# A change to a kernel

A Trainium2 kernel in Tile. Each change is traced through the code before it is run; then its result is given, and at the end why.

## The inputs

From the reference program:

~~~python
D_MODEL = 1024
BATCH = 1
SEQ = 512
DEPTH = 2
HEAD_DIM = 64
GRID_W = 64
BLOCK = 128
NA_HEADS = 8
NA_ROW_K = 8
NA_COL_K = 16
SW_Q_HEADS = 8
SW_KV_HEADS = 2
SW_WINDOW = 128
DIFF_HEADS = 4
N_BRANCH = 3
BRANCH_W = 512
D_FF = 2816
ROPE_THETA = 10000.0
EPS = 1e-6
NEG = -1e30
A_W = NA_HEADS * HEAD_DIM
B_QW = SW_Q_HEADS * HEAD_DIM
B_KVW = SW_KV_HEADS * HEAD_DIM
C_QKW = 2 * DIFF_HEADS * HEAD_DIM
C_VW = DIFF_HEADS * 2 * HEAD_DIM
SPLIT_SIZES = (A_W, A_W, A_W, B_QW, B_KVW, B_KVW, C_QKW, C_QKW, C_VW, N_BRANCH * D_MODEL)
IN_COLS = sum(SPLIT_SIZES)
DEPTH_2 = 1
N_META = 16
NEG_INF = -1e30
SWA_WINDOW = 128
SWA_Q_HEADS = 8
SWA_KV_HEADS = 2
SWA_GROUP = SWA_Q_HEADS // SWA_KV_HEADS
FOX_HEADS = 8
LRU_WIDTH = D_MODEL // 2
LRU_BLOCKS = 8
LRU_BLOCK_DIM = LRU_WIDTH // LRU_BLOCKS
CONV_WIDTH = 4
LRU_C = 8.0
REL_BUCKETS = 32
REL_MAX_DIST = 128
D_FF_2 = ((-(-8 * D_MODEL // 3)) + 255) // 256 * 256
IN_COLS_2 = sum(SPLIT_SIZES_2)
_drawn_inputs = setup_inputs
def setup_inputs(seed=0):
    out = dict(first_inputs(seed))
    for name, value in second_inputs(seed + 1).items():
        if name != "x":
            out[name + "_2"] = value
    return out
def setup_inputs(seed=0):
    import zlib
    import numpy as np
    out = dict(_drawn_inputs(seed))
    spreads = {}
    factors = {'sw_sink': 8.0,
     'rel_bias_table_2': 3.363,
     'norm_mix_2': 4.657,
     'swa_sinks_2': 200.0,
     'conv_b_2': 3.486,
     'lru_b_r_2': 32.579,
     'lru_b_i_2': 8.0,
     'norm_ffn_2': 7.299}
    for name, (base, spread) in spreads.items():
        noise = np.random.default_rng([zlib.crc32(name.encode()), seed]).standard_normal(out[name].shape)
        drawn = base * np.exp(spread * noise) if base else spread * noise
        out[name] = __import__('jax').numpy.asarray(drawn.astype(out[name].dtype))
    for name, factor in factors.items():
        out[name] = (out[name] * factor).astype(out[name].dtype)
    return out
~~~

## The kernel

This version passes the check below. Parts that the changes do not touch are left out, as marked.

~~~python
import math
from contextlib import ExitStack
import numpy as np
import concourse.bass as bass
import concourse.tile as tile
from concourse import mybir
from concourse.masks import make_identity
from concourse._compat import with_exitstack
F32 = mybir.dt.float32
F32R = mybir.dt.float32r
I32 = mybir.dt.int32
AF = mybir.ActivationFunctionType
ALU = mybir.AluOpType
PSUM = bass.MemoryType.PSUM
P = 128
D = 1024
KD = D // P
NX = 512
NM = 16
T = NX + NM
FF = 2816
NF = FF // P
FH = NF // 2
# ... lines 24 to 27 left out
FULL1 = [(NM, T)]
HALF1 = [(NM, 272), (272, T)]
HALF2 = [(0, 272), (272, T)]
BLK = [(0, 16), (16, 144), (144, 272), (272, 400), (400, 528)]
C_QA, C_KA, C_VA, C_QB, C_KB, C_VB, C_QC, C_KC, C_VC, C_GL = (
    0, 512, 1024, 1536, 2048, 2176, 2304, 2816, 3328, 3840)
E_QA, E_KA, E_VA, E_QF, E_KF, E_VF, E_FL, E_XC, E_YC, E_GL = (
# ... lines 35 to 66 left out
def net(ctx: ExitStack, tc: tile.TileContext, A: dict, out: bass.AP):
    nc = tc.nc
    V, S, G, TE = nc.vector, nc.scalar, nc.gpsimd, nc.tensor
    def cols(ap, a, b):
        return ap[:, a:b]
    cp = ctx.enter_context(tc.tile_pool(name="const", bufs=1))
    act = ctx.enter_context(tc.tile_pool(name="act", bufs=1))
    rp = ctx.enter_context(tc.tile_pool(name="raw", bufs=2))
    wp = ctx.enter_context(tc.tile_pool(name="wgt", bufs=3))
    tp = ctx.enter_context(tc.tile_pool(name="tmp", bufs=2))
# ... lines 77 to 79 left out
    pv_ = ctx.enter_context(tc.tile_pool(name="pv", bufs=1, space=PSUM))
    def mbank():
        return pm.tile([P, 512], F32, tag="m", name="m")
    def abank():
        return pa.tile([P, 512], F32, tag="a", name="a")
    def tbank():
        return pt.tile([P, 512], F32, tag="t", name="t")
    def obank():
        return pv_.tile([P, 512], F32, tag="o", name="o")
    ident = cp.tile([P, P], F32, name="ident")
    make_identity(nc, ident)
    ones = cp.tile([P, P], F32, name="ones")
# ... lines 92 to 101 left out
    def tq(tag, bufs=None):
        return tp.tile([P, 272], F32, tag=tag, name=tag, bufs=bufs)
# ... lines 104 to 108 left out
    braw = tp.tile([P, 512], F32, tag="big", name="braw", bufs=2)
# ... lines 110 to 125 left out
    for name, src in (
# ... lines 127 to 131 left out
        ("lru_b_i", A["lru_b_i_2"][0].rearrange("(c p) -> c p", p=P)),
        ("lam", A["lru_lambda_2"][0].rearrange("(c p) -> c p", p=P)),
    ):
        BI[name] = r
        r = rows(braw, r, src)
    nb = r
    for b in range(2, 4):
        nc.sync.dma_start(xt[b], A["x"][0, b * P:(b + 1) * P, :])
    gt = cp.tile([P, ng], F32, name="gt")
    bt = cp.tile([P, nb], F32, name="bt")
    for src, dst, n in ((graw, gt, ng), (braw, bt, nb)):
        ps = tbank()
        TE.transpose(ps[:, :n], src[:n, :P], ident[:n, :n])
        V.tensor_copy(dst, ps[:, :n])
    gh = cp.tile([P, 32], F32, name="gh")
    GH = {"ffn1_post_g": 0, "ffn2_post_g": 16}
    for name, o in GH.items():
        V.tensor_scalar_mul(gh[:, o:o + 16], gt[:, GI[name]:GI[name] + 16], 0.5)
    bgh = cp.tile([P, 48], F32, name="bgh")
    V.tensor_scalar_mul(bgh, bt[:, BI["b_gate"]:BI["b_gate"] + 48], 0.5)
    def gain(name, l, m):
        return gt[:, GI[name] + 8 * l + m:GI[name] + 8 * l + m + 1]
# ... lines 154 to 174 stand in the diff
            col = r[:, c:c + 1]
            TE.matmul(ps[:, a:b], bass.AP(r.tensor, col.offset, [list(col.ap[0]), [0, P]]),
                      ident[:b - a, :b - a], start=True, stop=True)
        return ps[:, :chunks[-1][1]]
# ... lines 179 to 199 stand in the diff
            for j in range(2):
                for i in range(2):
                    m, b = 2 * m2 + j, (s[0] - NM) // P + i
                    TE.transpose(ps[:, (2 * j + i) * P:(2 * j + i + 1) * P], xt[b][:, m * P:(m + 1) * P], ident)
# ... lines 204 to 213 stand in the diff
    me_ = cp.tile([P, 256], F32, name="me_")
    ms_ = cp.tile([P, 384], F32, name="ms_")
    for dst, nm in ((cos, "c_cos"), (sin, "c_sin"), (mm_, "c_mm"), (me_, "c_me"), (ms_, "c_ms")):
        nc.sync.dma_start(dst, A[nm])
    lamt = cp.tile([P, 4], F32, name="lamt")
    lamv = [lamt[:, l:l + 1] for l in range(2)]
    sinkn = cp.tile([P, 48], F32, name="sinkn")
    bcast = lambda ap, off, n: bass.AP(ap.tensor, ap.offset + off, [[0, P], [1, n]])
    for l in range(2):
        nc.sync.dma_start(sinkn[:, 24 + 8 * l:32 + 8 * l], bcast(A["sw_sink"], 8 * l, 8))
    nc.sync.dma_start(sinkn[:, 40:48], bcast(A["swa_sinks_2"], 0, 8))
    V.tensor_scalar_mul(sinkn[:, 0:24], sinkn[:, 24:48], -1.0)
    subg = cp.tile([P, 2], F32, name="subg")
    for l in range(2):
        li = 0.8 - 0.6 * math.exp(-0.3 * l)
        lt = tp.tile([P, 512], F32, tag="big", name="lt", bufs=2)
        for j, nm in enumerate(("diff_lambda_q1", "diff_lambda_k1", "diff_lambda_q2", "diff_lambda_k2")):
            nc.sync.dma_start(lt[:, 64 * j:64 * j + 64], bcast(A[nm], 64 * l, 64))
        e = tp.tile([P, 2], F32, tag="le", name="le", bufs=1)
        for j in range(2):
            V.tensor_mul(lt[:, 128 * j:128 * j + 64], lt[:, 128 * j:128 * j + 64], lt[:, 128 * j + 64:128 * j + 128])
            V.tensor_reduce(e[:, j:j + 1], lt[:, 128 * j:128 * j + 64], axis=mybir.AxisListType.X, op=ALU.add)
# ... lines 236 to 239 left out
    def load(src):
        k, n = src.shape[0] // P, src.shape[1]
        raw = rp.tile([P, 2048], F32, tag="raw", name="raw")[:, :k * n].rearrange("p (k n) -> p k n", k=k)
        nc.sync.dma_start(raw, src.rearrange("(k p) n -> p k n", p=P))
        return raw
    def halve(hi, lo, raw):
        S.copy(hi, raw)
        V.tensor_sub(lo, raw, hi.bitcast(F32))
    def wtile(k, n=P, pool=None, tag="w", size=1024, bufs=None):
        pool = pool or wp
        return tuple(pool.tile([P, size], F32R, tag=tag + x, name=tag + x, bufs=bufs)[:, :k * n]
                     .rearrange("p (k n) -> p k n", k=k) for x in "hl")
    def split(raw, into=None):
        k, n = raw.shape[1:]
        out_ = []
        for hi, lo in into or [wtile(k, n)]:
            kk = hi.shape[1]
            halve(hi, lo, raw[:, len(out_):len(out_) + kk])
            out_ += [(hi[:, i], lo[:, i]) for i in range(kk)]
        return out_
    def spare(i, k):
        c = HALF1[1][0] + i * P
        return uh[:, :k, c:c + P], ul[:, :k, c:c + P]
    def uop(k, s):
        return uh[:, k, s[0]:s[1]], ul[:, k, s[0]:s[1]]
    def mm3(ps, w, x, ks, first=True, last=True):
        for i, k in enumerate(ks):
            hi, lo = w[i]
# ... lines 268 to 309 stand in the diff
                    for i, (k0, k1) in enumerate(kc):
                        r0 = (fh * FH + k0) * P
                        raw = load(cols(w_dn[r0:(fh * FH + k1) * P, :], ms[0] * P, (ms[1] + 1) * P))
                        for j, m in enumerate(ms):
                            into = spare(i, k1 - k0) if fh == 1 and m == 5 else wtile(k1 - k0, P, fp, "d", 768, 5)
                            W[m, k0] = split(raw[:, :, j * P:(j + 1) * P], [into])
                    groups = [(s, m) for m in ms for s in segs]
                    if fh == 1 and ms[0] == 4:
                        groups = [(s, 4) for s in segs]
                    if fh == 1 and ms[0] == 6:
                        groups = [(s, m) for s in halves for m in (6, 7, 5)]
                    for s, m in groups:
                        ps = mbank()[:, :s[1] - s[0]]
                        for k0, k1 in kc:
                            mm3(ps, W[m, k0], lambda k: (hh[:, k, s[0]:s[1]], hl[:, k, s[0]:s[1]]),
                                range(k0, k1), k0 == 0, k1 == FH)
                        (evac if fh else partial)(m, s, ps)
                        if fh == 1 and m == 5:
                            finish(s)
    def over_halves(s, halves):
        return [(i, hs) for i, hs in enumerate(halves) if hs[0] >= s[0] and hs[1] <= s[1]]
    def merge_unit(n, mp, w_in, gl0, w_br, br_rows, ops, segs, gbias, done):
        rg = load(cols(w_in, gl0 + n * D + mp * 256, gl0 + n * D + mp * 256 + 256))
        rbr = rp.tile([P, 2048], F32, tag="raw", name="rawb")[:, :1024].rearrange("p (k n) -> p k n", k=4)
# ... lines 334 to 341 left out
        for j in range(2):
            m = 2 * mp + j
            js = slice(j * P, (j + 1) * P)
            wg, wb = split(rg[:, :, js]), split(rbr[:, :, js])
            for s in segs:
                nn = s[1] - s[0]
                pg, pb = mbank()[:, :nn], mbank()[:, :nn]
                mm3(pg, wg, lambda k: uop(k, s), range(KD))
                mm3(pb, wb, lambda k: ops(k, s), range(4))
                t = tp.tile([P, 512], F32, tag="big", name="gt_", bufs=2)[:, :nn]
# ... lines 352 to 358 left out
    def out_proj(w_out, mh, ml, off, segs, halves, evac, finish):
# ... lines 360 to 366 left out
        W = {}
# ... lines 368 to 377 left out
        for s in halves:
            for m in (5, 6, 7, 3, 4):
                ps = mbank()[:, :s[1] - s[0]]
                mm3(ps, W[m], lambda k: op(k, s), range(KD))
                evac(m, s, ps)
            finish(s)
    def mix1(l, evac, finish):
        w_in = A["w_in"][l]
        with ExitStack() as st:
            mp_ = st.enter_context(tc.tile_pool(name="mix", bufs=1))
            tl = lambda nm, dt=F32: mp_.tile([P, NX], dt, name=nm, tag=nm)
            xq = [tl("xq%d" % i) for i in range(4)]
            xk = [tl("xk%d" % i) for i in range(4)]
            sq_ = [tl("sq%d" % i) for i in range(4)]
# ... lines 392 to 394 left out
            vs = mp_.tile([P, 4, P], F32, name="vs", tag="vs")
            def work(tag, bufs=3):
                return mp_.tile([P, 512], F32, tag=tag, name=tag, bufs=bufs)
            def wslot():
                return yslot("w", 0, 4)[:, :NX]
# ... lines 400 to 449 stand in the diff
                    hd = 2 * hp + e
                    pe = slice(64 * e, 64 * e + 64)
                    rt = yslot("rt", 4, 2)
                    rpb = A["na_rpb"]
                    for rr in range(8):
                        nc.sync.dma_start(
                            rt[16 * rr:16 * rr + 16, :249],
                            bass.AP(rpb.tensor, rpb.offset + PAD + (16 - l * 8 - hd) * RPB - 256 - (7 - rr) * 31,
# ... lines 458 to 460 left out
                    vm = bass.AP(rt.tensor, base.offset + 248, [list(base.ap[0]), [-16, 2], [-31, 8], [-1, 16]])
                    ve = bass.AP(rt.tensor, base.offset + 240, [list(base.ap[0]), [0, 2], [-31, 8], [-1, 16]])
                    v4 = lambda ap: ap.rearrange("p (j r c) -> p j r c", j=2, r=8)
                    G.tensor_sub(v4(bm[:, :256]), v4(mm_), vm)
                    G.tensor_sub(v4(bm[:, 256:512]), v4(me_), ve)
                    prs = [work("P", 4), work("P", 4)]
                    nm, sm = small("nm"), small("sm")
                    for g in range(4):
                        ps = abank()[:, :256]
                        kv = xk[hp][pe, :]
# ... lines 471 to 481 left out
                    for g2 in range(2):
# ... lines 483 to 491 left out
                        for i in range(2):
                            g = 2 * g2 + i
                            for c in range(2):
                                vt = (0, 3)[c] if g == 0 else g - 1 + c
                                TE.matmul(po[pe, g * P:(g + 1) * P], vn[:, vt, hd * 64:hd * 64 + 64],
                                          ptt[:, (2 * i + c) * P:(2 * i + c + 1) * P], start=c == 0, stop=c == 1)
                mid = lambda ap: ap.rearrange("p (r c) -> p r c", c=64)[:, :, 8:56].rearrange("p r (m i) -> p m r i", m=3)
                edge = lambda ap: ap.rearrange("p (r e i) -> p r e i", r=8, i=8)[:, :, 0::7, :]
                oh, ol = tl("xq%d" % hp, F32R), tl("xk%d" % hp, F32R)
                outs["a", hp] = oh, ol
                for pv, fv in ((po[:, P:].rearrange("p (m r i) -> p m r i", m=3, r=8), mid),
                               (po[:, :P].rearrange("p (r e i) -> p r e i", r=8, e=2), edge)):
                    S.copy(fv(oh), pv)
                    V.tensor_sub(fv(ol), pv, fv(oh.bitcast(F32)))
            def rope(ps, dst, by):
                a, b = wslot(), wslot()
                V.tensor_mul(a, ps, by)
                for q in range(4):
                    nc.sync.dma_start(b[32 * q:32 * q + 32, :], a[32 * (q ^ 1):32 * (q ^ 1) + 32, :])
                G.tensor_mul(b, b, sin)
                V.tensor_mul(a, a, cos)
                V.tensor_add(dst, a, b)
            for hp in range(4):
                na_pair(hp)
            for pr in range(2):
                raw = rp.tile([P, 2048], F32, tag="raw", name="raw").rearrange("p (k n) -> p k n", k=KD)
                for j in range(2):
                    for b in range(2):
# ... lines 520 to 527 stand in the diff
                    vt = wslot()
                    V.tensor_mul(vt, ps, rb[:, NM:])
                    to_tokens(vt, vs)
            project(load(cols(w_in, C_KB, C_KB + 256)), ev_kv)
            def sw_pair(jp):
                po = obank()
                for e in range(2):
                    hd = jp + 4 * e
                    pe = slice(64 * e, 64 * e + 64)
                    nm, sm = small("nm"), small("sm")
                    for n in range(4):
                        k0, k1 = max(0, n - 1), min(4, n + 2)
                        w = (k1 - k0) * P
                        ps = abank()[:, :w]
                        TE.matmul(ps, sq_[jp][pe, n * P:(n + 1) * P], sk[pe, k0 * P:k1 * P], start=True, stop=True)
# ... lines 543 to 545 left out
                        sink = sinkn[:, 8 * l + hd:8 * l + hd + 1]
                        V.tensor_copy(px[:, w:], sink)
                        V.tensor_tensor_reduce(out=pp, in0=ps, in1=ms_[:, mo:mo + w], scale=1.0, scalar=sink,
                                               op0=ALU.add, op1=ALU.min, accum_out=nm[:, n:n + 1])
# ... lines 550 to 553 left out
                        ps = tbank()
                        for c in range(k1 - k0):
                            TE.transpose(ps[:, c * P:(c + 1) * P], pp[:, c * P:(c + 1) * P], ident)
                        ptt = work("pt", 3)
                        S.copy(ptt[:, :w], ps[:, :w])
                        for c in range(k1 - k0):
                            TE.matmul(po[pe, n * P:(n + 1) * P], vs[:, k0 + c, 64 * e:64 * e + 64],
                                      ptt[:, c * P:(c + 1) * P], start=c == 0, stop=c == k1 - k0 - 1)
                oh, ol = tl("sq%d" % jp, F32R), tl("so%d" % jp, F32R)
                outs["b", jp] = oh, ol
                S.copy(oh, po)
                V.tensor_sub(ol, po, oh.bitcast(F32))
            for jp in range(4):
                sw_pair(jp)
            dq = [tl("dq%d" % i) for i in range(4)]
# ... lines 569 to 579 stand in the diff
                project(raw, ev)
            def diff_head(hd):
                po = obank()
                for n in range(4):
                    prs = [work("P", 4), work("P", 4)]
                    nm, sm = small("nm"), small("sm")
                    for t in range(2):
                        pe = slice(64 * t, 64 * t + 64)
                        ps = abank()
                        TE.matmul(ps, dq[hd][pe, n * P:(n + 1) * P], dk[hd][pe, :], start=True, stop=True)
# ... lines 590 to 595 left out
                    V.scalar_tensor_tensor(pr_, pr_, sm[:, 0:1], prs[1], ALU.mult, ALU.subtract)
                    ps = tbank()
                    for c in range(4):
                        TE.transpose(ps[:, c * P:(c + 1) * P], pr_[:, c * P:(c + 1) * P], ident)
                    ptt = work("pt", 3)
                    S.copy(ptt, ps)
                    for c in range(4):
                        TE.matmul(po[:, n * P:(n + 1) * P], vn[:, c, hd * P:(hd + 1) * P], ptt[:, c * P:(c + 1) * P],
                                  start=c == 0, stop=c == 3)
                dq[hd], dk[hd] = tl("dq%d" % hd), tl("dk%d" % hd)
                V.tensor_copy(dq[hd], po)
                S.activation(dk[hd], po, AF.Square)
            for hd in range(4):
# ... lines 609 to 615 stand in the diff
                outs["c", hd] = oh, ol
                S.copy(oh, rr)
                V.tensor_sub(ol, rr, oh.bitcast(F32))
            gb = lambda n, m: bgh[:, 24 * l + 8 * n + m:24 * l + 8 * n + m + 1]
            mk = lambda b: (lambda k, s: tuple(o[:, s[0] - NM:s[1] - NM] for o in outs[b, k]))
            for n, (ops, br, done) in enumerate(((mk("a"), None, "first"), (mk("b"), "gqa", ""), (mk("c"), None, ""))):
                for mp in range(4):
                    merge_unit(n, mp, w_in, C_GL, A["w_branch"][l, n], br, ops, FULL1, gb, done)
            mh = [tl("%s%d" % (t, i), F32R) for t in ("xq", "xk") for i in range(4)]
            ml = [tl("%s%d" % (t, i), F32R) for t in ("sq", "so") for i in range(4)]
            out_proj(A["w_out"][l], mh, ml, NM, FULL1, HALF1, evac, finish)
    def log_sigmoid(x, shape, tag):
# ... lines 628 to 631 left out
        S.activation(a, a, AF.Tanh, scale=1.0 / 16)
        V.tensor_scalar(b, a, -1.0, 1.0, ALU.mult, ALU.add)
# ... lines 634 to 636 left out
        for _ in range(3):
# ... lines 638 to 648 left out
        V.scalar_tensor_tensor(x, c, -2.0, a, ALU.mult, ALU.add)
    def mix2(evac, finish):
        w_in = A["w_in_2"][0]
        with ExitStack() as st:
            mp_ = st.enter_context(tc.tile_pool(name="mix2", bufs=1))
            tl = lambda nm, dt=F32: mp_.tile([P, T], dt, name=nm, tag=nm)
            outs = {}
            xc = [tl("xc%d" % i) for i in range(4)]
# ... lines 657 to 660 left out
            ak = tl("ak")
            vf = mp_.tile([P, 5, NX], F32, name="vf", tag="vf")
            va = mp_.tile([P, 5, P], F32, name="va", tag="va")
            def work(tag, bufs=3, n=T):
                return mp_.tile([P, n], F32, tag=tag, name=tag, bufs=bufs)
# ... lines 666 to 681 stand in the diff
                for b in range(4):
                    a0, a1 = BLK[b + 1]
                    TE.transpose(ps[:, b * P:(b + 1) * P], src[:, a0:a1], ident)
                V.tensor_copy(dst[:, 1:, :], ps.rearrange("p (b f) -> p b f", b=4))
                ps = tbank()
                TE.transpose(ps[:NM, :P], src[:, :NM], ident)
# ... lines 688 to 695 stand in the diff
            project(load(cols(w_in, E_FL, E_FL + 8)),
                    lambda j, ps, s: V.tensor_mul(cum[:8, s[0]:s[1]], ps, rb[:8, s[0]:s[1]]))
            V.tensor_scalar_add(cum[:8, :], cum[:8, :], fb[:8, 0:1])
            lsg = small("lsg", 4, 1)
            V.tensor_copy(lsg, bt[:, BI["lam"]:BI["lam"] + 4])
            log_sigmoid(lsg, (P, 4), "lsa")
            V.tensor_scalar_mul(lsg, lsg, -4.0)
            for c in range(4):
                x3 = yslot("l0", 0, 1)
                V.tensor_scalar(x3, xc[c], bias("conv_w", 12 + c), bias("conv_b", c), ALU.mult, ALU.add)
                for d in range(1, 4):
                    V.scalar_tensor_tensor(x3[:, d:], xc[c][:, :T - d], bias("conv_w", 4 * (3 - d) + c), x3[:, d:],
                                           ALU.mult, ALU.add)
                gates = []
                for nm_, wn, bn in ((1, "lru_w_r_2", "lru_b_r"), (2, "lru_w_i_2", "lru_b_i")):
                    bd = mp_.tile([P, P], F32, tag="bd", name="bd", bufs=1)
                    V.memset(bd, 0.0)
                    for e in range(2):
                        nc.sync.dma_start(bd[64 * e:64 * e + 64, 64 * e:64 * e + 64], A[wn][0, 2 * c + e])
                    g_ = yslot("l%d" % nm_, nm_, 1)
                    for s in HALF2:
# ... lines 717 to 720 left out
                rg, ig = gates
# ... lines 722 to 745 left out
            for pr in range(2):
# ... lines 747 to 751 left out
                def ev(j, ps, s):
                    if s[0] == 0:
                        vts[j] = yslot("vt", 4, 2)
                    V.tensor_mul(vts[j][:, s[0]:s[1]], ps, rb[:, s[0]:s[1]])
                    if s[1] == T:
                        to_tokens(vts[j], vf[:, :, (2 * pr + j) * P:(2 * pr + j + 1) * P])
                project(raw, ev)
            for pr in range(2):
                raw = rp.tile([P, 2048], F32, tag="raw", name="raw").rearrange("p (k n) -> p k n", k=KD)
# ... lines 761 to 767 left out
            def ev_kv(j, ps, s):
                if j == 0:
                    V.tensor_mul(ak[:, s[0]:s[1]], ps, rb[:, s[0]:s[1]])
                    return
                if s[0] == 0:
                    vts[0] = yslot("vt", 4, 2)
                V.tensor_mul(vts[0][:, s[0]:s[1]], ps, rb[:, s[0]:s[1]])
                if s[1] == T:
                    to_tokens(vts[0], va)
# ... lines 777 to 787 left out
            def fox_pair(hp):
                po = obank()
                o0 = small("o0", NM, 2)
                for e in range(2):
                    hd = 2 * hp + e
                    hs = slice(hd * 64, hd * 64 + 64)
# ... lines 794 to 801 left out
                    for n, (a0, a1) in enumerate(BLK):
# ... lines 803 to 807 left out
                        parts = [(0, a0, cb[:q, :a0]), (a0, a1, cd)] if n else [(0, a1, cd)]
# ... lines 809 to 815 left out
                        for i, (b0, b1, by) in enumerate(parts):
                            src = ps2[:, :P] if wide and i else ps[:q, b0:b1]
# ... lines 818 to 831 left out
                        ps, c0 = (tbank(), 0) if wide else (ps, n * P)
                        TE.transpose(ps[:NM, c0:c0 + q], pr_[:q, :NM], ident[:q, :q])
                        S.copy(ptt[:NM, :q], ps[:NM, c0:c0 + q])
                        dst = po[pe, a0 - NM:a1 - NM] if n else abank()[pe, :NM]
# ... lines 836 to 847 left out
            def swa_pair(jp):
                po = obank()
                o0 = small("o0", NM, 2)
                for e in range(2):
                    hd = jp + 4 * e
# ... lines 853 to 857 left out
                    for n, (a0, a1) in enumerate(BLK):
# ... lines 859 to 873 left out
                        dst = po[pe, a0 - NM:a1 - NM] if n else abank()[pe, :NM]
# ... lines 875 to 883 left out
                        for i, b in enumerate(blks):
                            kk = BLK[b][1] - BLK[b][0]
                            if n <= 1:
                                S.copy(ptt[:kk, i * P:i * P + q], ps[:kk, i * P:i * P + q])
                            TE.matmul(dst, va[:kk, b, 64 * e:64 * e + 64], ptt[:kk, i * P:i * P + q],
                                      start=i == 0, stop=i == len(blks) - 1)
                        if n == 0:
                            S.copy(o0[pe, :], dst)
                oh, ol = tl("aq%d" % jp, F32R), ao[:, jp, :]
                outs["a", jp] = oh, ol
                for pv, a0, a1 in ((o0, 0, NM), (po, NM, T)):
                    S.copy(oh[:, a0:a1], pv)
                    V.tensor_sub(ol[:, a0:a1], pv, oh[:, a0:a1].bitcast(F32))
# ... lines 897 to 899 left out
            mk = lambda b: (lambda k, s: tuple(o[:, s[0]:s[1]] for o in outs[b, k]))
            for n, ops, br, done in ((2, mk("c"), None, "first"), (1, mk("b"), None, ""), (0, mk("a"), "gqa", "")):
                for mp in range(4):
                    merge_unit(n, mp, w_in, E_GL, A["w_branch_2"][0, n], br, ops, HALF2, lambda n, m: 0.0, done)
            mh = [tl("%s%d" % (t, i), F32R) for t in ("xc", "yc") for i in range(4)]
            ml = [tl("%s%d" % (t, i), F32R) for t in ("fq", "fk") for i in range(4)]
            out_proj(A["w_out_2"][0], mh, ml, 0, HALF2, HALF2, evac, finish)
    ac = {}
# ... lines 908 to 915 stand in the diff
        def evac(m, s, ps):
            if add:
                V.tensor_add(y[:, m, s[0]:s[1]], ps, y[:, m, s[0]:s[1]])
            else:
                V.tensor_copy(y[:, m, s[0]:s[1]], ps)
            note(y, m, s, HALF1)
        return evac
    def finish_y(gpost, gpre, meta=False):
# ... lines 924 to 930 stand in the diff
                G.tensor_add(h[:, m, a:b], h[:, m, a:b], u[:, :b - a])
# ... lines 932 to 941 stand in the diff
    def evac_h(m, s, ps):
        part_h(m, s, ps)
        note(h, m, s, HALF2)
    def finish_h(g):
# ... lines 946 to 964 stand in the diff
                V.scalar_tensor_tensor(ot, banks[c, m4], r[:, c:c + 1], yflat[:, 512 * m4:512 * m4 + 512],
                                       ALU.mult, ALU.mult)
                c0 = t0 - NM + c * P
                nc.sync.dma_start(out[0, c0:c0 + P, 512 * m4:512 * m4 + 512], ot)
    gn = lambda name, l=0: (lambda m: gain(name, l, m))
    ghalf = lambda name, l: (lambda m: gh[:, GH[name] + 8 * l + m:GH[name] + 8 * l + m + 1])
    for l in range(2):
        ffn(A["ffn1_w_gu"][l], A["ffn1_w_down"][l], FULL1, HALF1, part_y, evac_y(True),
            finish_y(ghalf("ffn1_post_g", l), gn("mix_pre_g", l)))
        mix1(l, evac_y(False), finish_y(gn("mix_post_g", l), gn("ffn2_pre_g", l)))
        if l == 1:
            mt = tp.tile([P, 512], F32, tag="big", name="mt", bufs=2)
            for i in range(2):
                nc.sync.dma_start(mt[32 * i:32 * i + NM, :], A["meta_tokens_2"][:, 512 * i:512 * i + 512])
            for m in range(KD):
                ps = tbank()
                p0 = 32 * (m // 4)
                TE.transpose(ps[:, :NM], mt[p0:p0 + NM, m % 4 * P:(m % 4 + 1) * P], ident[p0:p0 + NM, p0:p0 + NM])
                V.tensor_copy(h[:, m, :NM], ps[:, :NM])
        nxt = gn("norm_mix_2") if l else gn("ffn1_pre_g", 1)
        ffn(A["ffn2_w_gu"][l], A["ffn2_w_down"][l], FULL1, HALF1, part_y, evac_y(True),
            finish_y(ghalf("ffn2_post_g", l), nxt, l == 1))
    for m in range(KD):
        enter(m, 0, NM, gain("norm_mix_2", 0, m))
    mix2(evac_h, finish_h(gn("norm_ffn_2")))
    nc.sync.dma_start(yflat[:, :D], bcast(A["norm_final_2"], 0, D))
    ffn(A["w_ffn_in_2"][0], A["w_ffn_out_2"][0], HALF2, HALF2, part_h, evac_h, finish_out)
_INS = [
    "x", "ffn1_pre_g", "ffn1_w_gu", "ffn1_w_down", "ffn1_post_g", "mix_pre_g", "w_in", "na_rpb", "sw_sink",
    "diff_lambda_q1", "diff_lambda_k1", "diff_lambda_q2", "diff_lambda_k2", "diff_subln_g", "w_branch", "b_gate",
    "w_out", "mix_post_g", "ffn2_pre_g", "ffn2_w_gu", "ffn2_w_down", "ffn2_post_g", "meta_tokens_2",
    "rel_bias_table_2", "norm_mix_2", "w_in_2", "swa_sinks_2", "fox_forget_bias_2", "conv_w_2", "conv_b_2",
    "lru_w_r_2", "lru_b_r_2", "lru_w_i_2", "lru_b_i_2", "lru_lambda_2", "w_branch_2", "w_out_2", "norm_ffn_2",
    "w_ffn_in_2", "w_ffn_out_2", "norm_final_2",
]
def kernel(**inputs):
# ... lines 1001 to 1004 left out
    data = {n: np.ascontiguousarray(inputs[n]) for n in _INS}
# ... lines 1006 to 1011 left out
    o = nc.dram_tensor("out_0_dram", (1, NX, D), F32, kind="ExternalOutput").ap()
# ... lines 1013 to 1016 left out
~~~

## The check

Each version is built for the chip and then run in the instruction-level simulator with its race detector on. The run must end, and the outputs must be finite and agree with the reference within bounds. A version can fail by a data race, a semaphore race, a deadlock, NaN or inf, wrong values, a read of memory that it has not written, or a refusal by the build. The simulator fills memory that was never written with NaN and refuses most reads of bytes that still belong to an earlier tile. Tile gives a tile its slot at its first write; tiles of one tag take their slots in the order in which the code first writes them, while other ready work may be reordered; a deadlock over slots is found when the kernel is built. The race detector takes semaphore waits and drains, with what follows from them, as order. Queue order serves between TensorE's matmuls and transposes, except in the row-tile case below; on another engine it does not order a compute instruction's write after an earlier compute instruction's read, whatever the distance. It also counts as data races, when nothing orders them, two engines on one PSUM bank and 32-partition quadrant, reads included; two matmuls from different row tiles of one tiling mode into one bank and quadrant; and two Pool instructions in which different Q7 cores both read or both write the same 16 partitions, the cores being counted from each operand's start partition. A wait on an engine's compute instruction covers its earlier compute instructions. Most reads of SBUF or PSUM bytes last written under another tensor's name are refused, padding included.

## Change 1, to the kernel above

~~~diff
--- before.py
+++ after.py
@@ -154,21 +154,22 @@
     def bias(name, i):
         return bt[:, BI[name] + i:BI[name] + i + 1]
     rb = act.tile([P, T], F32, name="rb")
-    def rs_small(acc, chunks, n):
+    def add_up(ps, sq, chunks, first, last):
+        for c, (a, b) in enumerate(chunks):
+            TE.matmul(ps[:b - a, c:c + 1], sq[:, a:b], ones[:, 0:1], start=first and c == 0,
+                      stop=last and c == len(chunks) - 1)
+    def rs_small(ps, chunks, n):
         cn, nc_ = chunks[0][1] - chunks[0][0], len(chunks)
-        ps = abank()
-        for c, (a, b) in enumerate(chunks):
-            TE.matmul(ps[:cn, c:c + 1], acc[:, a:b], ones[:, 0:1], start=True, stop=True)
         t4 = tp.tile([P, 16], F32, tag="rs", name="rs", bufs=2)
         v, w, r, q = (t4[:cn, 4 * i:4 * i + nc_] for i in range(4))
         V.tensor_scalar(v, ps[:cn, :nc_], 1.0 / n, EPS, ALU.mult, ALU.add)
-        V.tensor_scalar_mul(w, v, -0.5)
         V.tensor_scalar(r.bitcast(I32), v.bitcast(I32), 1, None, ALU.arith_shift_right)
         V.tensor_scalar(r.bitcast(I32), r.bitcast(I32), -1.0, float(0x5F3759DF), ALU.mult, ALU.add)
-        for _ in range(3):
-            V.tensor_mul(q, r, r)
-            V.tensor_mul(q, q, w)
-            V.scalar_tensor_tensor(r, q, 1.5, r, ALU.add, ALU.mult)
+        V.tensor_mul(q, r, r)
+        V.tensor_mul(q, q, v)
+        V.tensor_scalar(w, q, 0.375, -1.25, ALU.mult, ALU.add)
+        V.tensor_mul(w, w, q)
+        V.scalar_tensor_tensor(r, w, 1.875, r, ALU.add, ALU.mult)
         return r
     def spread(r, chunks, ps):
         for c, (a, b) in enumerate(chunks):
@@ -179,21 +180,23 @@
     def chunked(n):
         k = 2 if n == 256 else 4
         return [(i * n // k, (i + 1) * n // k) for i in range(k)]
-    def sumsq(src, acc, first):
+    def sumsq(src, ps, first, last):
         n = src.shape[-1]
-        if first:
-            S.activation(acc[:, :n], src, AF.Square)
-        else:
-            sq = tq("sq", 2)
-            S.activation(sq[:, :n], src, AF.Square)
-            V.tensor_add(acc[:, :n], acc[:, :n], sq[:, :n])
+        sq = tq("sq", 3)
+        S.activation(sq[:, :n], src, AF.Square)
+        add_up(ps, sq, chunked(n), first, last)
     def enter(m, a, b, g, src=None):
         src = h[:, m, a:b] if src is None else src
         S.activation(uh[:, m, a:b], src, AF.Copy, scale=g)
         V.scalar_tensor_tensor(ul[:, m, a:b], src, g, uh[:, m, a:b].bitcast(F32), ALU.mult, ALU.subtract)
-    def set_rb(s, acc):
+    def set_rb(s, ps):
         ch = chunked(s[1] - s[0])
-        S.copy(rb[:, s[0]:s[1]], spread(rs_small(acc, ch, D), ch, tbank()))
+        S.copy(rb[:, s[0]:s[1]], spread(rs_small(ps, ch, D), ch, tbank()))
+    later = []
+    def flush():
+        for f in later:
+            f()
+        later.clear()
     for s in HALF1:
         for m2 in range(KD // 2):
             ps = tbank()
@@ -204,10 +207,10 @@
             for j in range(2):
                 enter(2 * m2 + j, s[0], s[1], gain("ffn1_pre_g", 0, 2 * m2 + j), ps[:, 256 * j:256 * j + 256])
             V.tensor_copy(h[:, 2 * m2:2 * m2 + 2, s[0]:s[1]], ps.rearrange("p (j t) -> p j t", j=2))
-        acc = tq("accn", 2)
+        hs = abank()
         for m in range(KD):
-            sumsq(h[:, m, s[0]:s[1]], acc, m == 0)
-        set_rb(s, acc)
+            sumsq(h[:, m, s[0]:s[1]], hs, m == 0, m == KD - 1)
+        set_rb(s, hs)
     cos = cp.tile([P, NX], F32, name="cos")
     sin = cp.tile([P, NX], F32, name="sin")
     mm_ = cp.tile([P, 256], F32, name="mm_")
@@ -268,42 +271,66 @@
             xh, xl = x(k)
             for j, (a, b) in enumerate(((hi, xh), (hi, xl), (lo, xh))):
                 TE.matmul(ps, a, b, start=first and i == 0 and j == 0, stop=last and i == len(ks) - 1 and j == 2)
+    def lead(ws, segs, halves):
+        flush()
+        if segs == halves:
+            parts = [[mbank()[:, :s[1] - s[0]] for s in halves[:1]] for w in ws]
+            for p, w in zip(parts, ws):
+                p.append((obank() if p is parts[-1] else mbank())[:, :halves[1][1] - halves[1][0]])
+            out_ = [list(zip(segs, p)) for p in parts]
+        else:
+            banks = [mbank() for w in ws]
+            parts = [[b[:, s[0] - segs[0][0]:s[1] - segs[0][0]] for s in halves] for b in banks]
+            out_ = [[(segs[0], b)] for b in banks]
+        for w, p in zip(ws, parts):
+            mm3(p[0], w, lambda k: uop(k, halves[0]), range(KD))
+        for k in range(KD):
+            for w, p in zip(ws, parts):
+                mm3(p[1], w[k:k + 1], lambda k: uop(k, halves[1]), [k], k == 0, k == KD - 1)
+        return out_
     def ffn(w_gu, w_dn, segs, halves, partial, evac, finish):
         with ExitStack() as st:
             fp = st.enter_context(tc.tile_pool(name="ffn", bufs=1))
             hh = fp.tile([P, FH, T], F32R, name="hh")
             hl = fp.tile([P, FH, T], F32R, name="hl")
-            unit = 0
+            raws = {}
+            def weights(i):
+                f, up = divmod(i, 2)
+                if f not in raws:
+                    n = 1 if f == FH - 1 else 2 if f < FH - 1 else 1 + (f < NF - 1)
+                    for g in range(2):
+                        raw = load(cols(w_gu, g * FF + f * P, g * FF + (f + n) * P))
+                        for j in range(n):
+                            raws.setdefault(f + j, []).append(raw[:, :, j * P:(j + 1) * P])
+                into = None
+                if i in (3, 4):
+                    f_ = 7 + 2 * (i - 3)
+                    into = [tuple(x[:, f_:f_ + 2, :].rearrange("p f t -> p (f t)")[:, :KD * P]
+                                  .rearrange("p (k n) -> p k n", k=KD) for x in (hh, hl))]
+                return split(raws[f][up], into)
+            nl = 3 if segs != halves else 2
+            pre = lead([weights(i) for i in range(nl)], segs, halves)
+            def product(i, s, bank):
+                if i < nl:
+                    return dict(pre[i])[s]
+                ps = bank()[:, :s[1] - s[0]]
+                mm3(ps, W[i % 2], lambda k: uop(k, s), range(KD))
+                return ps
             for fh in range(2):
-                for f0 in range(0, FH, 2):
-                    nf = min(2, FH - f0)
-                    c0 = (fh * FH + f0) * P
-                    rg = load(cols(w_gu, c0, c0 + nf * P))
-                    ru = load(cols(w_gu, FF + c0, FF + c0 + nf * P))
-                    for j in range(nf):
-                        f = f0 + j
-                        js = slice(j * P, (j + 1) * P)
-                        W = []
-                        for raw in (rg, ru):
-                            into = None
-                            if unit in (3, 4):
-                                f_ = 7 + 2 * (unit - 3)
-                                into = [tuple(x[:, f_:f_ + 2, :].rearrange("p f t -> p (f t)")[:, :KD * P]
-                                              .rearrange("p (k n) -> p k n", k=KD) for x in (hh, hl))]
-                            unit += 1
-                            W.append(split(raw[:, :, js], into))
-                        for s in (halves if fh == 0 and f < 4 else segs):
-                            n = s[1] - s[0]
-                            pg, pu = mbank()[:, :n], mbank()[:, :n]
-                            mm3(pg, W[0], lambda k: uop(k, s), range(KD))
-                            mm3(pu, W[1], lambda k: uop(k, s), range(KD))
-                            sg = tp.tile([P, 512], F32, tag="big", name="sg", bufs=2)[:, :n]
-                            rs = rb[:, s[0]:s[1]]
-                            V.tensor_mul(sg, pg, rs)
-                            S.activation(sg, sg, AF.Silu)
-                            G.tensor_mul(sg, sg, rs)
-                            V.tensor_mul(sg, sg, pu)
-                            halve(hh[:, f, s[0]:s[1]], hl[:, f, s[0]:s[1]], sg)
+                for f in range(FH):
+                    i = 2 * (fh * FH + f)
+                    W = [None if i + u < nl else weights(i + u) for u in range(2)]
+                    for s in segs:
+                        n = s[1] - s[0]
+                        pg = product(i, s, mbank)
+                        pu = product(i + 1, s, obank if i + 1 == nl else mbank)
+                        sg = tp.tile([P, 512], F32, tag="big", name="sg", bufs=2)[:, :n]
+                        rs = rb[:, s[0]:s[1]]
+                        V.tensor_mul(sg, pg, rs)
+                        S.activation(sg, sg, AF.Silu)
+                        G.tensor_mul(sg, sg, rs)
+                        V.tensor_mul(sg, sg, pu)
+                        halve(hh[:, f, s[0]:s[1]], hl[:, f, s[0]:s[1]], sg)
                 kc = [(0, 6), (6, FH)]
                 W = {}
                 for ms in ([0, 1], [2, 3], [4, 5], [6, 7]):
@@ -400,50 +427,49 @@
             def small(tag, n=4, bufs=4):
                 return mp_.tile([P, n], F32, tag=tag, name=tag, bufs=bufs)
             rbq = mp_.tile([P, NX], F32, name="rbq")
-            for a, b in HALF1:
-                S.mul(rbq[:, a - NM:b - NM], rb[:, a:b], -0.125)
             early = []
             for i in (0, 2):
                 early.append([tuple(tl("%s%d" % (t, i + j), F32R).rearrange("p (k n) -> p k n", k=4)
                                     for t in ("dq", "dk")) for j in range(2)])
-            units = [0]
-            def project(raw, evac_, halves=None):
+            raws = [load(cols(w_in, c, c + 256)) for c in (C_QA, C_KA)]
+            tiles = [raw[:, :, j * P:(j + 1) * P] for raw in raws for j in range(2)]
+            pre = [p[0][1] for p in lead([split(x) for x in tiles[:3]], FULL1, HALF1)]
+            for a, b in HALF1:
+                S.mul(rbq[:, a - NM:b - NM], rb[:, a:b], -0.125)
+            def project(raw, evac_, at=9, done=()):
                 for j in range(raw.shape[2] // P):
-                    u = units[0]
-                    units[0] += 1
-                    w = split(raw[:, :, j * P:(j + 1) * P], early[u - 3] if u in (3, 4) else None)
-                    for s in (halves or FULL1):
-                        ps = mbank()[:, :s[1] - s[0]]
-                        mm3(ps, w, lambda k: uop(k, s), range(KD))
-                        evac_(j, ps, (s[0] - NM) // 64, (s[1] - NM) // 64)
-            def na_q(dst, ps, r0, r1):
+                    ps = done[j] if j < len(done) else None
+                    if ps is None:
+                        ps = mbank()
+                        w = split(raw[:, :, j * P:(j + 1) * P], early[at + j] if at + j < 2 and at + j >= 0 else None)
+                        mm3(ps, w, lambda k: uop(k, FULL1[0]), range(KD))
+                    evac_(j, ps)
+            def na_q(dst, ps):
                 pv = ps.rearrange("p (r c) -> p r c", c=64)
-                rv = rbq[:, 64 * r0:64 * r1].rearrange("p (r c) -> p r c", c=64)
+                rv = rbq.rearrange("p (r c) -> p r c", c=64)
                 mid = lambda x: x[:, :, 8:56].rearrange("p r (m i) -> p r m i", m=3)
                 edge = lambda x: x.rearrange("p r (e i) -> p r e i", i=8)[:, :, 0::7, :]
-                V.tensor_mul(dst[:, P:].rearrange("p (m r i) -> p r m i", m=3, r=8)[:, r0:r1], mid(pv), mid(rv))
-                V.tensor_mul(dst[:, :P].rearrange("p (r e i) -> p r e i", r=8, e=2)[:, r0:r1], edge(pv), edge(rv))
-            def na_k(dst, ps, r0, r1):
+                V.tensor_mul(dst[:, P:].rearrange("p (m r i) -> p r m i", m=3, r=8), mid(pv), mid(rv))
+                V.tensor_mul(dst[:, :P].rearrange("p (r e i) -> p r e i", r=8, e=2), edge(pv), edge(rv))
+            def na_k(dst, ps):
                 fv = lambda x: x.rearrange("p (r j c) -> p r j c", j=4, c=16)
-                V.tensor_mul(dst.rearrange("p (j r c) -> p r j c", j=4, r=8)[:, r0:r1], fv(ps),
-                             fv(rb[:, NM + 64 * r0:NM + 64 * r1]))
+                V.tensor_mul(dst.rearrange("p (j r c) -> p r j c", j=4, r=8), fv(ps), fv(rb[:, NM:]))
             def to_tokens(src, dst):
                 ps = tbank()
                 for b in range(4):
                     TE.transpose(ps[:, b * P:(b + 1) * P], src[:, b * P:(b + 1) * P], ident)
                 V.tensor_copy(dst, ps.rearrange("p (b f) -> p b f", b=4))
             for pr in range(2):
-                hv = HALF1 if pr == 0 else None
-                raw = load(cols(w_in, C_QA + pr * 256, C_QA + pr * 256 + 256))
-                project(raw, lambda j, ps, r0, r1: na_q(xq[2 * pr + j], ps, r0, r1), hv)
-                raw = load(cols(w_in, C_KA + pr * 256, C_KA + pr * 256 + 256))
-                project(raw, lambda j, ps, r0, r1: na_k(xk[2 * pr + j], ps, r0, r1), hv)
+                raw = raws[0] if pr == 0 else load(cols(w_in, C_QA + pr * 256, C_QA + pr * 256 + 256))
+                project(raw, lambda j, ps: na_q(xq[2 * pr + j], ps), 9, () if pr else pre[:2])
+                raw = raws[1] if pr == 0 else load(cols(w_in, C_KA + pr * 256, C_KA + pr * 256 + 256))
+                project(raw, lambda j, ps: na_k(xk[2 * pr + j], ps), 9 if pr else -1, () if pr else pre[2:])
                 raw = load(cols(w_in, C_VA + pr * 256, C_VA + pr * 256 + 256))
-                def ev(j, ps, r0, r1):
+                def ev(j, ps):
                     vt = wslot()
-                    na_k(vt, ps, r0, r1)
+                    na_k(vt, ps)
                     to_tokens(vt, vn[:, :, (2 * pr + j) * P:(2 * pr + j + 1) * P])
-                project(raw, ev)
+                project(raw, ev, 9 if pr else 1)
             def na_pair(hp):
                 po = obank()
                 for e in range(2):
@@ -520,8 +546,8 @@
                         c = C_QB + 256 * b + 64 * (2 * pr + j)
                         nc.sync.dma_start(raw[:, :, P * j + 64 * b:P * j + 64 * b + 64],
                                           cols(w_in, c, c + 64).rearrange("(k p) n -> p k n", p=P))
-                project(raw, lambda j, ps, r0, r1: rope(ps, sq_[2 * pr + j], rbq))
-            def ev_kv(j, ps, r0, r1):
+                project(raw, lambda j, ps: rope(ps, sq_[2 * pr + j], rbq))
+            def ev_kv(j, ps):
                 if j == 0:
                     rope(ps, sk, rb[:, NM:])
                 else:
@@ -569,11 +595,11 @@
             dk = [tl("dk%d" % i) for i in range(4)]
             for pr in range(2):
                 raw = load(cols(w_in, C_QC + pr * 256, C_QC + pr * 256 + 256))
-                project(raw, lambda j, ps, r0, r1: rope(ps, dq[2 * pr + j], rbq))
+                project(raw, lambda j, ps: rope(ps, dq[2 * pr + j], rbq))
                 raw = load(cols(w_in, C_KC + pr * 256, C_KC + pr * 256 + 256))
-                project(raw, lambda j, ps, r0, r1: rope(ps, dk[2 * pr + j], rb[:, NM:]))
+                project(raw, lambda j, ps: rope(ps, dk[2 * pr + j], rb[:, NM:]))
                 raw = load(cols(w_in, C_VC + pr * 256, C_VC + pr * 256 + 256))
-                def ev(j, ps, r0, r1):
+                def ev(j, ps):
                     vt = wslot()
                     V.tensor_mul(vt, ps, rb[:, NM:])
                     to_tokens(vt, vn[:, :, (2 * pr + j) * P:(2 * pr + j + 1) * P])
@@ -609,7 +635,9 @@
                 diff_head(hd)
             for hd in range(4):
                 ch = [(P * i, P * i + P) for i in range(4)]
-                ps = spread(rs_small(dk[hd], ch, P), ch, abank())
+                ps = abank()
+                add_up(ps, dk[hd], ch, True, True)
+                ps = spread(rs_small(ps, ch, P), ch, tbank())
                 rr = work("pt", 3)
                 V.scalar_tensor_tensor(rr, dq[hd], subg[:, l:l + 1], ps, ALU.mult, ALU.mult)
                 oh, ol = tl("dq%d" % hd, F32R), tl("dk%d" % hd, F32R)
@@ -666,16 +694,21 @@
             def small(tag, n=2, bufs=4):
                 return mp_.tile([P, n], F32, tag=tag, name=tag, bufs=bufs)
             rbq = tl("rbq")
+            raw = load(cols(w_in, E_XC, E_XC + 256))
+            pre = lead([split(raw[:, :, j * P:(j + 1) * P]) for j in range(2)], HALF2, HALF2)
             for a, b in HALF2:
                 S.mul(rbq[:, a:b], rb[:, a:b], -0.125)
-            def project(raw, evac_):
+            def project(raw, evac_, done=None):
                 n_ = raw.shape[2]
                 for j0 in range(0, n_, P):
-                    w = split(raw[:, :, j0:min(j0 + P, n_)])
                     mw = min(P, n_ - j0)
+                    w = None if done else split(raw[:, :, j0:min(j0 + P, n_)])
                     for s in HALF2:
-                        ps = mbank()[:mw, :s[1] - s[0]]
-                        mm3(ps, w, lambda k: uop(k, s), range(KD))
+                        if done:
+                            ps = dict(done[j0 // P])[s]
+                        else:
+                            ps = mbank()[:mw, :s[1] - s[0]]
+                            mm3(ps, w, lambda k: uop(k, s), range(KD))
                         evac_(j0 // P, ps, s)
             def to_tokens(src, dst):
                 ps = tbank()
@@ -688,8 +721,10 @@
                 V.tensor_copy(dst[:NM, 0, :], ps[:NM, :P])
             for nm_, dst, c in (("xc", xc, E_XC), ("yc", yc, E_YC)):
                 for pr in range(2):
-                    raw = load(cols(w_in, c + pr * 256, c + pr * 256 + 256))
-                    project(raw, lambda j, ps, s: V.tensor_mul(dst[2 * pr + j][:, s[0]:s[1]], ps, rb[:, s[0]:s[1]]))
+                    head = pr == 0 and dst is xc
+                    raw = raw if head else load(cols(w_in, c + pr * 256, c + pr * 256 + 256))
+                    project(raw, lambda j, ps, s: V.tensor_mul(dst[2 * pr + j][:, s[0]:s[1]], ps, rb[:, s[0]:s[1]]),
+                            pre if head else None)
             fb = small("fb", 1, 1)
             nc.sync.dma_start(fb[:8], A["fox_forget_bias_2"].rearrange("l h -> h l"))
             cum = tl("cum")
@@ -908,8 +943,10 @@
     def note(x, m, s, halves):
         for i, (a, b) in over_halves(s, halves):
             if m == 0:
-                ac[i] = tq("acc%d" % i, 1)
-            sumsq(x[:, m, a:b], ac[i], m == 0)
+                ac[i] = abank(), []
+            ps, seen = ac[i]
+            seen.append(m)
+            sumsq(x[:, m, a:b], ps, len(seen) == 1, len(seen) == KD)
     def part_y(m, s, ps):
         S.copy(y[:, m, s[0]:s[1]], ps)
     def evac_y(add):
@@ -924,7 +961,7 @@
         def finish(s):
             a, b = s
             ch = chunked(b - a)
-            ps = spread(rs_small(ac[HALF1.index(s)], ch, D), ch, tbank())
+            ps = spread(rs_small(ac[HALF1.index(s)][0], ch, D), ch, tbank())
             for m in range(KD):
                 u = tq("u", 2)
                 V.scalar_tensor_tensor(u[:, :b - a], y[:, m, a:b], gpost(m), ps, ALU.mult, ALU.mult)
@@ -932,10 +969,10 @@
                 enter(m, a, b, gpre(m))
             if meta and a == NM:
                 a = 0
-            acc = tq("accn", 2)
+            hs = abank()
             for m in range(KD):
-                sumsq(h[:, m, a:b], acc, m == 0)
-            set_rb((a, b), acc)
+                sumsq(h[:, m, a:b], hs, m == 0, m == KD - 1)
+            later.append(lambda: set_rb((a, b), hs))
         return finish
     def part_h(m, s, ps):
         V.tensor_add(h[:, m, s[0]:s[1]], ps, h[:, m, s[0]:s[1]])
@@ -946,19 +983,19 @@
         def finish(s):
             for m in range(KD):
                 enter(m, s[0], s[1], g(m))
-            set_rb(s, ac[HALF2.index(s)])
+            ps = ac[HALF2.index(s)][0]
+            later.append(lambda: set_rb(s, ps))
         return finish
     def finish_out(s):
         t0 = max(s[0], NM)
         ch = [(t0 - s[0], t0 - s[0] + P), (t0 - s[0] + P, t0 - s[0] + 2 * P)]
         banks = {}
-        for m4 in range(2):
-            for c in range(2):
-                banks[c, m4] = ((abank, tbank), (tbank, obank))[c][m4]()
-                for j in range(4):
-                    TE.transpose(banks[c, m4][:, j * P:(j + 1) * P],
-                                 h[:, 4 * m4 + j, t0 + c * P:t0 + (c + 1) * P], ident)
-        r = rs_small(ac[HALF2.index(s)], ch, D)
+        for c, m4, bank in ((0, 0, tbank), (0, 1, tbank), (1, 0, obank), (1, 1, abank)):
+            if bank is abank:
+                r = rs_small(ac[HALF2.index(s)][0], ch, D)
+            banks[c, m4] = bank()
+            for j in range(4):
+                TE.transpose(banks[c, m4][:, j * P:(j + 1) * P], h[:, 4 * m4 + j, t0 + c * P:t0 + (c + 1) * P], ident)
         for c in range(2):
             for m4 in range(2):
                 ot = tp.tile([P, 512], F32, tag="big", name="ot", bufs=2)
~~~

### Trace

1. Hunks in order.
 - `add_up`/`rs_small`: square sums are added in PSUM columns by matmuls against `ones[:, 0:1]`; the three Newton steps become one third-order step.
 - `sumsq`, `set_rb`, `later`/`flush`: tag "sq" gets 3 slots; the accumulator is a bank of tag "a"; `set_rb` is deferred.
 - Entry loop: `hs = abank()` per half.
 - `lead`, `ffn`: the first 3 or 2 weight units run half by half into "m" banks, plus the "o" bank; `weights(i)` loads on demand.
 - `mix1`: `lead` on three units, `project` on whole banks, `early` chosen by `at`.
 - diff norm: `add_up`, then `spread` into `tbank()`.
 - `mix2`: `lead` on two units.
 - `note`: `ac[i] = abank(), []`.
 - `finish_y`, `finish_h`: deferred `set_rb`.
 - `finish_out`: bank order, and `rs_small(ac[...][0], ch, D)`.

2. `add_up` flags. Does `start=first and c == 0` spoil columns 1 and up? The first matmul clears the bits over the bank for the quadrants written. Column 1 then finds its bit clear and overwrites; later m add. All chunks in one call have equal length, so the same quadrants are covered. The Trainium skill's PSUM page gives this as a working idiom for disjoint columns, which these are.

3. The rsqrt step. With q = v·r², the factor is 1.875 − 1.25q + 0.375q², which is 1 at q = 1. The magic guess is off by up to about 3.4 %, so q − 1 reaches about 0.07 and the remaining error is about 0.3125·0.07³, near 1e-4. Three Newton steps reached fp32 rounding before. Whether 1e-4 fits the bounds cannot be told; it remains a lesser worry.

4. `lead` with `segs != halves`: three "m" banks, each holding columns 0:256 and 256:512. Does the second `start` damage the first part? Part 0 of every unit has ended before part 1 begins, and clearing bits leaves data. In part 1, `w[k:k+1]` with ks `[k]` gives index 0, start at k = 0, stop at k = 7. Sound. With `segs == halves`: m, m, m and o, four banks, written in that order.

5. `product`. FULL, nl = 3: f = 0 takes pre[0] and pre[1]; f = 1 takes pre[2], with unit 3 in `obank()`. Unit 3 borrows hh[:, 7:9] and unit 4 hh[:, 9:11], before f = 7 writes there. HALF2, nl = 2: f = 0 takes both; f = 1 uses fresh banks. The load widths: f = 0..9 in pairs, f = 10 alone, then 11, 13, .., 19 in pairs and 21 alone (n = 1 + (21 < 21) = 1). The 22 columns are covered. The slot counts of pm, pa and pt are in left-out lines.

6. Tag "a" lifetimes. In a down projection ac[0] and ac[1] open at m = 0, two banks. `finish(half 0)` reads ac[0] in `rs_small`, and only then writes `hs`, so that bank can be reused; half 1 likewise. The two `hs` are read by `flush()`, the first line of the next `lead`, ahead of any new `abank` write. The slots form no cycle on two banks.

7. Is `rb` ready for its readers after deferral? `ffn` reads `rb` after `lead`; `mix1` and `mix2` write `rbq` after `lead`. `later.append(lambda: set_rb((a, b), hs))` captures the locals of one `finish` call, so halves do not mix. With `meta`, a = 0 and n = 272; `sumsq` uses `chunked(272)` and `set_rb` the same list, four chunks of 68. Consistent.

8. `finish_y` with HALF1: both halves are 256 wide, `chunked` gives 2×128, in `note` and in `finish` alike. The diff norm uses one `ch` for both `add_up` and `rs_small`. Good.

9. `finish_out` is where the chunk lists need comparing again. The writer is `note`: `sumsq(x[:, m, a:b], ps, ...)` with (a, b) from HALF2, whose first entry is (0, 272). There n = 272, so `chunked` gives (0,68), (68,136), (136,204), (204,272). The matmuls write `ps[:68, 0]` to `ps[:68, 3]`, and nothing else in that bank.

10. The reader for s = (0, 272): t0 = max(0, 16) = 16, so `ch = [(16, 144), (144, 272)]`. In `rs_small`, cn = 128 and nc_ = 2, and `V.tensor_scalar(v, ps[:cn, :nc_], ...)` reads partitions 0..127 of columns 0 and 1. Partitions 68..127 of that tile have no writer. Before the change the accumulator was an SBUF tile of 272 token columns, and `rs_small` cut it by whatever `ch` it received; that freedom is gone.

11. Could something fill partitions 68..127 in time? The matmul output names M = 68 partitions; on 68..95 only the bits are set and data is untouched, and 96..127 lies in an unwritten quadrant. The bank comes from tag "a", used earlier by attention scores over 128 partitions, so the bytes hold an earlier tile's data. Even the written rows are the wrong tokens: partition 0 of column 0 is token 0, where token 16 is expected. For s = (272, 528), `chunked(256)` is 2×128 and equals `ch`, so only the first half fails.

12. Remaining `finish_out` lines: two "t" banks and the "o" bank, then `rs_small` frees ac[0] before `abank()` is written. No deadlock there. Pool instructions are the same kinds as before, and "sq" growth is about 1 KiB against the removed "acc" and "accn" tiles.

13. Weighing: the mismatched read in `finish_out` for half 0 occurs on every schedule, late in the run. The 1e-4 rsqrt error would matter only at the comparison, after it. Nothing earlier was found. The forecast is that the simulator refuses the read of partitions 68..127, as stale bytes of an earlier bank tile; failing that, the outputs for tokens 16..271 would be scaled wrongly.

Verdict before the run: it reads memory that it has not written, or goes out of bounds (chance of passing: 3 in 100).

### Result

The version read memory that it had not written, or went out of bounds.

~~~text
RuntimeError: Attempt to read data for psum tensor a_30327 (id: 1401) accessed memory that's potentially conflicting with
  - a_23927 (line 84, id: 1176)
~~~

## Trying a fix

Steps 9 to 11 found this fault. The reader a_30327 is likely `ac[0]`, whose columns have 68 written rows while `finish_out` reads 128; a_23927 is the earlier tag "a" bank whose bytes remain below them. Writer and reader need one token cut.

~~~diff
--- before.py
+++ after.py
@@ -181,9 +181,11 @@
         k = 2 if n == 256 else 4
         return [(i * n // k, (i + 1) * n // k) for i in range(k)]
-    def sumsq(src, ps, first, last):
+    def token_cut(n):
+        return [(n - 2 * P, n - P), (n - P, n)]
+    def sumsq(src, ps, first, last, cut=chunked):
         n = src.shape[-1]
         sq = tq("sq", 3)
         S.activation(sq[:, :n], src, AF.Square)
-        add_up(ps, sq, chunked(n), first, last)
+        add_up(ps, sq, cut(n), first, last)
     def enter(m, a, b, g, src=None):
         src = h[:, m, a:b] if src is None else src
@@ -941,5 +943,5 @@
             out_proj(A["w_out_2"][0], mh, ml, 0, HALF2, HALF2, evac, finish)
     ac = {}
-    def note(x, m, s, halves):
+    def note(x, m, s, halves, cut=chunked):
         for i, (a, b) in over_halves(s, halves):
             if m == 0:
@@ -947,5 +949,5 @@
             ps, seen = ac[i]
             seen.append(m)
-            sumsq(x[:, m, a:b], ps, len(seen) == 1, len(seen) == KD)
+            sumsq(x[:, m, a:b], ps, len(seen) == 1, len(seen) == KD, cut)
     def part_y(m, s, ps):
         S.copy(y[:, m, s[0]:s[1]], ps)
@@ -980,4 +982,7 @@
         part_h(m, s, ps)
         note(h, m, s, HALF2)
+    def evac_out(m, s, ps):
+        part_h(m, s, ps)
+        note(h, m, s, HALF2, token_cut)
     def finish_h(g):
         def finish(s):
@@ -989,5 +994,5 @@
     def finish_out(s):
         t0 = max(s[0], NM)
-        ch = [(t0 - s[0], t0 - s[0] + P), (t0 - s[0] + P, t0 - s[0] + 2 * P)]
+        ch = token_cut(s[1] - s[0])
         banks = {}
         for c, m4, bank in ((0, 0, tbank), (0, 1, tbank), (1, 0, obank), (1, 1, abank)):
@@ -1026,5 +1031,5 @@
     mix2(evac_h, finish_h(gn("norm_ffn_2")))
     nc.sync.dma_start(yflat[:, :D], bcast(A["norm_final_2"], 0, D))
-    ffn(A["w_ffn_in_2"][0], A["w_ffn_out_2"][0], HALF2, HALF2, part_h, evac_h, finish_out)
+    ffn(A["w_ffn_in_2"][0], A["w_ffn_out_2"][0], HALF2, HALF2, part_h, evac_out, finish_out)
 _INS = [
     "x", "ffn1_pre_g", "ffn1_w_gu", "ffn1_w_down", "ffn1_post_g", "mix_pre_g", "w_in", "na_rpb", "sw_sink",
~~~

For n = 272 the final writer and reader both use (16, 144) and (144, 272); for 256 both use two chunks from 0. All 128 rows of both columns are written, with the right tokens. No tile or slot is added, and the mixer keeps its four chunks of 68. The main remaining risk is the comparison that the refused read hid: the single rsqrt step leaves about 1e-4. Chance of passing: 82 in 100.

The patched version passed the check.

The pass confirms that one cut for writer and reader ends the refused read, and that the outputs with the single rsqrt step meet the bounds; the patched version was not run on a chip. The patch cures the fault and gives up no part of the change: only the final sums drop tokens 0 to 15, which `finish_out` never outputs. The other printed writers and readers of square sums already share a chunk list.

## Why change 1 failed

The rule that decides is the check's own: most reads of bytes last written under another tensor's name are refused, this one included. Before the change `rs_small` made its column sums itself, from the `ch` it was given, so the rows written and the rows read could not differ.

A run on a chip would go wrong too (not run): the Trainium skill's PSUM page says unwritten bytes keep old data, so the output would be scaled wrongly without an error.

The trace in hindsight. Steps 9 to 11 decided it, by comparing the writer's chunk list with the reader's. The result agrees with step 11 that the foreign bytes belong to a tag "a" tile; that they came from attention scores is a guess, since the message gives the line in `abank` that makes every such tile. Step 6 speaks of two banks although the count for "a" is not printed; the patched version keeps that arrangement and builds. Step 3's error near 1e-4 recounts as 0.3125 × 0.07³, about 1.07e-4; the patched version keeps that single step and meets the bounds.

To carry over. When a sum moves from a tile indexed by token to one already cut into partition chunks, compare the writer's chunk list with each reader's for every segment, including the odd-sized one.
